# A change to a kernel

A Trainium2 kernel in raw Bass. Each change is traced through the code before it is run; then its result is given, and at the end why.

## The inputs

From the reference program:

~~~python
D_MODEL = 1024
BATCH = 1
SEQ = 128
DEPTH = 2
DEC_BATCH = 1
DEC_SEQ = 256
PAST_LEN = 128
GRID_W = 64
N_MIXERS = 2
N_RWKV_LAYERS = (DEPTH + 1) // 2
N_NA_LAYERS = DEPTH // 2
HEAD_DIM = 64
N_HEADS = D_MODEL // HEAD_DIM
DECAY_LORA = 64
ICLR_LORA = 64
GATE_LORA = 128
WIN_ROWS = 8
WIN_COLS = 16
N_GROUPS = 4
EXPERTS_PER_GROUP = 4
N_EXPERTS = N_GROUPS * EXPERTS_PER_GROUP
TOP_K_IN_GROUP = 2
D_EXPERT = 256
N_MOD = 6
NORM_EPS = 1e-6
GN_EPS = 64e-5
ATTN_BLOCK = 128
kernel_name = 'bidir_rwkv7_natten_hmoe_step'
~~~

The reference program's inputs, by name, type and shape:

~~~text
x_prompt: float32 [1, 128, 1024]
x_sample: float32 [1, 256, 1024]
c: float32 [1, 1024]
state_rwkv: float32 [1, 1, 2, 16, 64, 64]
cache_na_k: float32 [1, 1, 128, 16, 64]
cache_na_v: float32 [1, 1, 128, 16, 64]
c_ctx: float32 [1024]
norm_mix: float32 [2, 1024]
norm_ffn: float32 [2, 1024]
ada_w: float32 [2, 1024, 6144]
ada_b: float32 [2, 6144]
rwkv_mu: float32 [1, 6, 1024]
rwkv_w_r: float32 [1, 1024, 1024]
rwkv_w_k: float32 [1, 1024, 1024]
rwkv_w_v: float32 [1, 1024, 1024]
rwkv_w_o: float32 [1, 1024, 1024]
rwkv_w0: float32 [1, 2, 1024]
rwkv_w1: float32 [1, 2, 1024, 64]
rwkv_w2: float32 [1, 2, 64, 1024]
rwkv_a0: float32 [1, 2, 1024]
rwkv_a1: float32 [1, 2, 1024, 64]
rwkv_a2: float32 [1, 2, 64, 1024]
rwkv_g1: float32 [1, 1024, 128]
rwkv_g2: float32 [1, 128, 1024]
rwkv_k_k: float32 [1, 1024]
rwkv_k_a: float32 [1, 1024]
rwkv_r_k: float32 [1, 16, 64]
rwkv_lnx_g: float32 [1, 1024]
rwkv_lnx_b: float32 [1, 1024]
na_w_qkv: float32 [1, 1024, 3072]
na_w_o: float32 [1, 1024, 1024]
na_rpb: float32 [1, 16, 15, 31]
moe_w_grp: float32 [2, 1024, 4]
moe_b_grp: float32 [2, 4]
moe_w_exp: float32 [2, 1024, 16]
moe_b_exp: float32 [2, 16]
moe_w1: float32 [2, 16, 1024, 256]
moe_w3: float32 [2, 16, 1024, 256]
moe_w2: float32 [2, 16, 256, 1024]
final_norm: float32 [1024]
~~~

## The kernel

This version passes the check below. Parts that the changes do not touch are left out, as marked.

~~~python
from contextlib import ExitStack
import numpy as np
import concourse.bass as bass
from concourse import mybir
F32 = mybir.dt.float32
BF16 = mybir.dt.bfloat16
I32 = mybir.dt.int32
ALU = mybir.AluOpType
ACT = mybir.ActivationFunctionType
AX = mybir.AxisListType
P = 128
D = 1024
DC = D // P
# ... lines 14 to 16 left out
H, HD = 16, 64
NS = 6
PIECE = 2048
# ... lines 20 to 29 left out
LEVELS = (4, 5)
# ... lines 31 to 39 left out
S_Y, S_PF, S_PB, S_AF, S_AB, S_R, S_K, S_V, S_NKK = range(9)
NSLAB = 9
def constants():
    s = np.arange(P)
    same = (s[:, None] // HD) == (s[None, :] // HD)
    out = {
        "c_ident": np.eye(P),
        "c_mean": np.full((P, P), 1.0 / D),
        "c_block": same * 1.0,
    }
    hs = np.zeros((P, DC, H))
    for c in range(DC):
        for p in range(P):
            hs[p, c, 2 * c + p // HD] = 1.0
    out["c_headsum"] = hs.reshape(P, DC * H)
    out["c_headcast"] = np.ascontiguousarray(hs.transpose(2, 1, 0)).reshape(H, DC * P)
    reset = np.ones((P, NT, P + 1))
    reset[:, :, 0] = 0.0
    out["c_reset"] = reset.reshape(P, NT * (P + 1))
    earlier = s[:, None] < s[None, :]
    causal = np.zeros((P, 2, 2, P))
    causal[:, 0, 0], causal[:, 0, 1] = earlier, earlier | np.eye(P, dtype=bool)
    causal[:, 1, 0], causal[:, 1, 1] = earlier.T, earlier.T | np.eye(P, dtype=bool)
    out["c_causal"] = causal.reshape(P, 4 * P)
    level = np.zeros((P, 2, len(LEVELS), HD))
    for i, l in enumerate(LEVELS):
        m = 1 << l
        for d in range(2):
            early = [n for n in range(P) if (n // m) % 2 == d]
            for j, n in enumerate(early):
                for t in range(P):
                    level[t, d, i, j] = float(t // (2 * m) == n // (2 * m) and (t // m) % 2 != d)
    out["c_level"] = level.reshape(P, 2 * len(LEVELS) * HD)
    out["c_lower"] = np.tile(np.tril(np.ones((16, 16)), -1).reshape(1, 256), (P, 1))
    col = np.arange(GRID)
    start = np.clip(col - WIN_C // 2, 0, GRID - WIN_C)[:, None]
    cap = np.where((col[None] >= start) & (col[None] < start + WIN_C), 3e38, -BIG)
    out["c_cap"] = np.concatenate([cap[::-1], cap[::-1]])
    sel = np.zeros((P, 4))
    for g in range(4):
        sel[32 * g + np.arange(4), np.arange(4)] = 1.0
    out["c_sel"] = sel
    fold = np.zeros((P, NG + NE))
    for g in range(4):
        fold[32 * g + np.arange(NG + NE), np.arange(NG + NE)] = 1.0
    out["c_fold"] = fold
    out["c_order"] = np.tile(np.arange(EPG, 0, -1.0), (P, NT)).reshape(P, NT * EPG)
    out["c_count"] = np.concatenate([np.tile(s, (P, 1)), s[:, None] + P * np.arange(2 * NT) + 1,
                                     np.tile(BT * np.arange(1.0, THRESHOLDS + 1), (P, 1)),
                                     np.tile([float(b) for pair in PAIR for b in pair] + [-1.0], (P, 1))], 1)
    return {k: np.ascontiguousarray(v, dtype=np.float32) for k, v in out.items()}
class Kernel:
    def __init__(self, nc, a, ctx):
        self.nc, self.a, self.ctx = nc, a, ctx
        self.taken = 0
        self.arrival = []
        self.used = {}
        self.plan = []
        sb = self.sb
        self.slab = sb("slab", [P, NSLAB, SLAB])
        self.ring = sb("ring", [P, NS, PIECE])
        self.ws = sb("ws", [P, 2 * 4864])
        self.ident = sb("ident", [P, P])
        self.mean = sb("mean", [P, P])
        self.vec = sb("vec", [P, NV])
        self.mod = sb("mod", [P, 96, 2])
        self.silu_c = sb("silu_c", [P, DC, 34])
        self.sel = sb("sel", [P, 4])
        self.eps = sb("eps", [P, 1])
        self.omka = sb("omka", [P, DC])
        self.sgate = sb("sgate", [P, T])
        self.s0t = sb("s0t", [P, 2, DC, HD])
        self.ep0 = sb("ep0", [P, 2, DC, NT])
        self.epe = sb("epe", [P, 2, DC, NT])
        self.headsum = sb("headsum", [P, DC, H])
        self.causal = sb("causal", [P, 2, 2, P], BF16)
        self.level = sb("level", [P, 2, len(LEVELS), HD], BF16)
        self.lower = sb("lower", [P, 256])
        self.ones16 = self.slab[:, S_NKK, 0:88].bitcast(BF16)
        spare = self.slab[:, S_K:S_NKK + 1, DC * T:SLAB].bitcast(I32)
        self.overflow_rows = spare[:, 0, 0:OVER]
        self.block_tokens = spare[:, 1, 0:PAIRS]
        self.block_rows = spare[:, 2, 0:PAIRS]
# ... lines 123 to 128 stand in the diff
    def sb(self, name, shape, dt=F32):
        return self.ctx.enter_context(self.nc.sbuf_tensor(name, shape, dt))
    def sem(self, name):
        self.phase_sems.append(self.nc.alloc_semaphore(name=name))
        return self.phase_sems[-1]
    def block(self):
        def run(body):
            with self.nc.Block() as block:
                body(block)
            self.nc.clear_and_free_semaphores(self.phase_sems)
            self.nc.all_engine_barrier()
            self.phase_sems = []
        return run
    def act3(self, s):
        return self.slab[:, s, 0:DC * T].rearrange("p (c t) -> p c t", c=DC)
    def tok3(self, s):
        return self.slab[:, s, 0:NT * D].rearrange("p (n d) -> p n d", n=NT)
    def p4(self, s):
        return self.slab[:, s, :].rearrange("p (c n t) -> p c n t", c=DC, n=NT)
def cols(w, j):
    return w[:, j * 256:(j + 1) * 256].rearrange("(c p) n -> p c n", p=P)
def add_pieces(k):
    a = k.a
    def whole(src, parts=DC):
        return lambda slot: [(k.ring[:, slot, :].rearrange("p (c n) -> p c n", c=parts), src)]
    def lora_in(slot):
        w = k.ring[:, slot, :].rearrange("p (g c n) -> p g c n", g=2, c=DC)
        return ([(w[:, 0, :, 64 * d:64 * d + 64], a["rwkv_w1"][0, d].rearrange("(c p) n -> p c n", p=P))
                 for d in range(2)]
                + [(w[:, 1, :, 64 * d:64 * d + 64], a["rwkv_a1"][0, d].rearrange("(c p) n -> p c n", p=P))
                   for d in range(2)])
    def gate_in(slot):
        w = k.ring[:, slot, 0:D].rearrange("p (c n) -> p c n", c=DC)
        return [(w, a["rwkv_g1"][0].rearrange("(c p) n -> p c n", p=P))]
    def lora_out(slot):
        return [(k.ring[:, slot, 0:D], a["rwkv_w2"][0].rearrange("d r n -> (d r) n")),
                (k.ring[:, slot, D:2 * D], a["rwkv_a2"][0].rearrange("d r n -> (d r) n"))]
    def gate_out(slot):
# ... lines 167 to 173 stand in the diff
    plan += [lora_out] + [None] * NS + [gate_out] + [whole(cols(a["rwkv_w_o"][0], j)) for j in range(4)] + [None] * 8
    def block_piece(name, layer, b):
        def piece(slot):
            return [(k.ring[:, slot, :], a[name][layer][b].rearrange("(p c) n -> p (c n)", p=P))]
        return piece
    def experts(layer):
        return [block_piece(n, layer, b) for s, pair in enumerate(PAIR) if s != SIDE
                for n in ("moe_w1", "moe_w3", "moe_w2") for b in pair if b < NE]
    plan += experts(0)
    plan += [whole(cols(a["na_w_qkv"][0], j)) for j in range(12)]
    plan += [whole(cols(a["na_w_o"][0], j)) for j in range(4)] + [None] * 2 + experts(1)
    k.plan = plan
    raised = [0] * NS
    for n, piece in enumerate(plan):
        raised[n % NS] += 16 * len(piece(n % NS)) if piece else 0
        k.arrival.append(raised[n % NS])
def load_piece(k, eng, n, first=0):
    if n >= len(k.plan) or k.plan[n] is None:
        return
    slot, before = n % NS, n - NS
    while before >= first and k.plan[before] is None and before not in k.used:
        before -= NS
    if before >= first and before in k.used:
        sem, value = k.used[before]
        eng.wait_ge(sem, value)
    for dst, src in k.plan[n](slot):
        eng.dma_start(dst, src).then_inc(k.ring_in[slot], 16)
def load_side(k, eng, layer, pieces):
    for i in pieces:
        name, e = (("moe_w1", "moe_w3", "moe_w2")[i // 2], PAIR[SIDE][i % 2])
        eng.dma_start(k.side[i], k.a[name][layer][e].rearrange("(p c) n -> p (c n)", p=P)).then_inc(k.side_in, 16)
def take_piece(k, eng, n):
    eng.wait_ge(k.ring_in[n % NS], k.arrival[n])
    return k.ring[:, n % NS, :]
def prefetch(k, eng, first, last):
    for n in range(first + NS, last + NS):
        load_piece(k, eng, n, first)
def piece_cols(w):
    return w.rearrange("p (c n) -> p c n", c=DC)
def load_tokens(k, eng, dst, sem):
    eng.dma_start(dst[:, 0, :], k.a["x_prompt"][0]).then_inc(sem, 16)
    eng.dma_start(dst[:, 1:NT, :], k.a["x_sample"][0].rearrange("(n p) d -> p n d", p=P)).then_inc(sem, 16)
def phase_inputs(k):
    nc, a = k.nc, k.a
    consts_in, vec_in, x_in = k.sem("consts_in"), k.sem("vec_in"), k.sem("x_in")
# ... lines 219 to 225 stand in the diff
    pieces = NS
    rvecs = [("norm_mix", 0, 16), ("norm_ffn", 16, 16), ("final_norm", 32, 8), ("c", 40, 8), ("c_ctx", 48, 8),
             ("rwkv_mu", 56, 48), ("rwkv_k_k", 104, 8), ("rwkv_k_a", 112, 8), ("rwkv_r_k", 120, 8)]
    @k.block()
    def _(block):
        @block.sync
        def _(sp):
            sp.dma_start(k.ident[:], a["c_ident"]).then_inc(consts_in, 16)
            for n, at, m in rvecs[0:5]:
# ... lines 235 to 240 stand in the diff
            for n, at, m in rvecs[5:]:
                act.dma_start(rows[0][at:at + m, :], flat(a[n])).then_inc(vec_in, 16)
            for n, at, m in (("rwkv_w0", 0, 16), ("rwkv_a0", 16, 16), ("rwkv_lnx_g", 32, 8), ("rwkv_lnx_b", 40, 8)):
# ... lines 244 to 254 stand in the diff
            nc.scalar.activation(k.silu_c[:, :, 3:4], c2[:, :, 0:1], ACT.Silu).then_inc(sig_c, 1)
            act.wait_ge(x_t, 4)
            nc.scalar.copy(x3[:, 4:8, :], k.psum[:, 4:8, 0:T]).then_inc(x_half, 1)
        @block.gpsimd
        def _(pool):
# ... lines 260 to 268 stand in the diff
            pe.wait_ge(vec_in, 16 * 14)
            at = 0
            for r in rows:
                n = r.shape[0]
# ... lines 273 to 278 stand in the diff
                    pe.wait_ge(vec_ok, 1)
                for n in range(NT):
                    last = nc.tensor.transpose(k.psum[:, c, n * P:(n + 1) * P], xt[:, n, c * P:(c + 1) * P], k.ident[:])
                last.then_inc(x_t, 1)
        @block.vector
        def _(dve):
            dve.wait_ge(vec_t, 1)
            nc.vector.tensor_copy(k.vec[:], vp).then_inc(vec_ok, 1)
            dve.wait_ge(vec_ok, 1)
            nc.vector.tensor_scalar(k.omka[:], k.vec[:, V_KA:V_KA + 8], -1.0, 1.0, ALU.mult, ALU.add).then_inc(x_half, 1)
            dve.wait_ge(x_t, 8)
            nc.vector.tensor_copy(x3[:, 0:4, :], k.psum[:, 0:4, 0:T]).then_inc(x_half, 1)
def flat(ap):
    names = "abcdef"[:len(ap.shape)]
    s = " ".join(names)
    if len(ap.shape) > 1:
        ap = ap.rearrange(f"{s} -> ({s})")
    return ap.rearrange("(r q) -> r q", q=P)
class Norm:
    ACT_PART, POOL_PART, DVE_PART = (0, 2, 4, 6), (1, 3, 5), (7,)
    SQ = 5000
    def __init__(self, k, name, x_slab, h_slab, tmp_slab, v_gain, mod_at, banks):
        self.k, self.mod_at = k, mod_at
        names = ("squared", "added", "summed", "rooted", "inverted", "spread", "scaled", "gained", "moved")
        (self.squared, self.added, self.summed, self.rooted, self.inverted, self.spread, self.scaled, self.gained, self.moved) = (
            k.sem(f"{name}_{n}") for n in names)
        self.x, self.h, self.tmp = k.act3(x_slab), k.act3(h_slab), k.act3(tmp_slab)
        self.gain = k.vec[:, v_gain:v_gain + DC]
        self.ms, self.rstd = k.psum[:, banks[0], 0:NT], k.psum[:, banks[1], 0:T]
        at = self.SQ
        self.total, self.sq = k.ws[:, at:at + T], [k.ws[:, at + T * (i + 1):at + T * (i + 2)] for i in range(2)]
        at += 3 * T
        self.root, self.inverse = k.ws[:, at:at + NT], k.ws[:, at + 4:at + 4 + NT]
        self.warm = k.ws[:, at + 8:at + 9]
        self.gs = k.ws[:, at + 16:at + 32].rearrange("p (c s) -> p c s", s=2)
    def square(self, act, c):
        dst = self.total if c == 0 else self.sq[c % 2]
        if c >= 3:
            act.wait_ge(self.added, c - 2)
        self.k.nc.scalar.activation(dst, self.x[:, c, :], ACT.Square).then_inc(self.squared, 1)
    def add(self, dve, c):
        dve.wait_ge(self.squared, c + 1)
        if c > 1:
            dve.wait_ge(self.added, c - 1)
        self.k.nc.vector.tensor_tensor(self.total, self.total, self.sq[c % 2], ALU.add).then_inc(self.added, 1)
    def mean_of_total(self, pe, sums=DC - 1):
        pe.wait_ge(self.added, sums)
        for n in range(NT):
            last = self.k.nc.tensor.matmul(self.ms[:, n:n + 1], self.total[:, P * n:P * n + P], self.k.mean[:, 0:1],
                                           start=True, stop=True)
        last.then_inc(self.summed, 1)
    def mean_of(self, c, squares):
        for n in range(NT):
            last = self.k.nc.tensor.matmul(self.ms[:, n:n + 1], squares[:, P * n:P * n + P], self.k.mean[:, 0:1],
                                           start=c == 0 and n == 0, stop=c == DC - 1 and n == NT - 1)
        last.then_inc(self.summed, 1)
    def warm_root(self):
        self.k.nc.scalar.activation(self.warm, self.k.eps[:], ACT.Sqrt).then_inc(self.moved, 1)
    def take_root(self, act, sums):
        act.wait_ge(self.summed, sums)
        self.k.nc.scalar.activation(self.root, self.ms, ACT.Sqrt, bias=self.k.eps[:]).then_inc(self.rooted, 1)
    def invert(self, dve):
        dve.wait_ge(self.rooted, 1)
        self.k.nc.vector.reciprocal(self.inverse, self.root).then_inc(self.inverted, 1)
    def broadcast(self, pe):
        pe.wait_ge(self.inverted, 1)
        for n in range(NT):
            last = self.k.nc.tensor.matmul(self.rstd[:, P * n:P * n + P], self.inverse[:, n:n + 1].to_broadcast([P, P]), self.k.ident[:],
                                           start=True, stop=True)
        last.then_inc(self.spread, 1)
    def scale(self, dve):
        dve.wait_ge(self.spread, 1)
        for c in range(DC):
            self.k.nc.vector.tensor_tensor(self.tmp[:, c, :], self.x[:, c, :], self.rstd, ALU.mult).then_inc(self.scaled, 1)
    def gains(self):
        at = self.mod_at + DC
        self.k.nc.vector.scalar_tensor_tensor(self.gs, self.k.mod[:, at:at + DC, :], 1.0,
                                              self.gain.unsqueeze(2).to_broadcast([P, DC, 2]), ALU.add, ALU.mult).then_inc(self.gained, 1)
    def shift_act(self, act, part):
        act.wait_ge(self.gained, 1)
        for c in part:
            act.wait_ge(self.scaled, c + 1)
            for s, (t0, t1) in enumerate(((0, CTX), (CTX, T))):
                self.k.nc.scalar.activation(self.h[:, c, t0:t1], self.tmp[:, c, t0:t1], ACT.Identity,
                                            bias=self.k.mod[:, self.mod_at + c, s:s + 1], scale=self.gs[:, c, s:s + 1]).then_inc(self.moved, 1)
    def shift_on(self, eng, ops, part):
        eng.wait_ge(self.gained, 1)
        for c in part:
            eng.wait_ge(self.scaled, c + 1)
            for s, (t0, t1) in enumerate(((0, CTX), (CTX, T))):
                ops.tensor_scalar(self.h[:, c, t0:t1], self.tmp[:, c, t0:t1], self.gs[:, c, s:s + 1],
                                  self.k.mod[:, self.mod_at + c, s:s + 1], ALU.mult, ALU.add).then_inc(self.moved, 1)
    def scale_final(self, dve):
        dve.wait_ge(self.spread, 1)
        for c in range(DC):
            self.k.nc.vector.scalar_tensor_tensor(self.h[:, c, :], self.x[:, c, :], self.gain[:, c:c + 1], self.rstd,
                                                  ALU.mult, ALU.mult).then_inc(self.scaled, 1)
# ... lines 376 to 382 stand in the diff
    norm = Norm(k, "mix0", S_Y, S_PF, S_NKK, V_NMIX, 0, (2, 3))
    squares = k.act3(S_AF)
    @k.block()
    def _(block):
# ... lines 387 to 398 stand in the diff
                    norm.broadcast(pe)
            pe.wait_ge(copied, 1)
            for t in range(4):
                last = nc.tensor.transpose(k.psum[:, 1, P * t:P * t + P], rows[:, P * t:P * t + P], k.ident[:])
# ... lines 403 to 409 stand in the diff
            for g in range(4):
                nc.scalar.activation(squares[:, 2 * g:2 * g + 2, :], norm.x[:, 2 * g:2 * g + 2, :], ACT.Square).then_inc(norm.squared, 1)
            norm.take_root(act, 1)
            act.wait_ge(multiplied, DC)
            nc.scalar.copy(rows, k.psum[:, 0, :]).then_inc(copied, 1)
            norm.shift_act(act, (0, 1, 2))
        @block.gpsimd
        def _(pool):
            norm.shift_on(pool, nc.gpsimd, (3, 4))
        @block.vector
        def _(dve):
            for i, m in enumerate((4, 2)):
                dve.wait_ge(norm.squared, 4) if i == 0 else dve.wait_ge(norm.added, 1)
                nc.vector.tensor_tensor(squares[:, 0:m, :], squares[:, 0:m, :], squares[:, m:2 * m, :], ALU.add).then_inc(norm.added, 1)
            dve.wait_ge(norm.added, 2)
            nc.vector.tensor_tensor(norm.total, squares[:, 0, :], squares[:, 1, :], ALU.add).then_inc(norm.added, 1)
            norm.invert(dve)
            norm.scale(dve)
            dve.wait_ge(turned, 1)
            bias = k.vec[:, V_ADAB:V_ADAB + 16].rearrange("p (g t) -> p g t", g=4)
            nc.vector.tensor_tensor(k.mod[:, 0:16, :].rearrange("p (g t) s -> p g t s", g=4), acc,
                                    bias.unsqueeze(3).to_broadcast([P, 4, 4, 2]), ALU.add).then_inc(added, 1)
            dve.wait_ge(added, 1)
            norm.gains()
            norm.shift_on(dve, nc.vector, (5, 6, 7))
def phase_rwkv_project(k):
    nc = k.nc
    first = k.taken
    k.taken += 14
    mixed = k.sem("mixed")
    proj, read_out = k.sem("proj"), k.sem("proj_read")
    step = k.sem("shift_step")
    h, dx = k.act3(S_PF), k.act3(S_PB)
    mix = [k.act3(S_AF), k.act3(S_AB)]
# ... lines 444 to 449 stand in the diff
    @k.block()
    def _(block):
        @block.vector
        def _(dve):
            n = 0
            for t0, t1_ in ((0, CTX), (CTX, T)):
                nc.vector.tensor_tensor(dx[:, :, t0 + 1:t1_ - 1], h[:, :, t0:t1_ - 2], h[:, :, t0 + 2:t1_], ALU.add).then_inc(step, 1)
                nc.vector.tensor_copy(dx[:, :, t0:t0 + 1], h[:, :, t0 + 1:t0 + 2]).then_inc(step, 1)
                nc.vector.tensor_copy(dx[:, :, t1_ - 1:t1_], h[:, :, t1_ - 2:t1_ - 1]).then_inc(step, 1)
            dve.wait_ge(step, 6)
            for g in range(2):
                nc.vector.scalar_tensor_tensor(dx[:, 4 * g:4 * g + 4, :], dx[:, 4 * g:4 * g + 4, :], 0.5,
                                               h[:, 4 * g:4 * g + 4, :], ALU.mult, ALU.subtract).then_inc(step, 1)
            dve.wait_ge(step, 8)
            for i, mu in enumerate(MIX_ORDER):
                if i >= 2:
                    dve.wait_ge(proj, i - 1 if i < 5 else 11)
                for c in range(DC):
                    nc.vector.scalar_tensor_tensor(mix[i % 2][:, c, :], dx[:, c, :], k.vec[:, V_MU + 8 * mu + c:V_MU + 8 * mu + c + 1],
                                                   h[:, c, :], ALU.mult, ALU.add).then_inc(mixed, 1)
        @block.tensor
        def _(pe):
            for i in range(3):
                if i != 1:
                    piece = take_piece(k, pe, first + i // 2)
                w = piece_cols(piece[:, D * (i % 2):D * (i % 2) + D])
                for c in range(DC):
                    pe.wait_ge(mixed, 8 * i + c + 1)
                    last = nc.tensor.matmul(bank(i)[:, 0:T], w[:, c, :], mix[i % 2][:, c, :], start=c == 0, stop=c == DC - 1)
                last.then_inc(proj, 1)
            k.used[first], k.used[first + 1] = (proj, 2), (proj, 3)
            o = 3
            for i in range(3, 5):
                for j in range(4):
                    n = first + 2 + 4 * (i - 3) + j
                    w = piece_cols(take_piece(k, pe, n))
                    for m in range(2):
                        if o >= 8:
                            pe.wait_ge(read_out, o - 7)
                        for c in range(DC):
                            if j == 0 and m == 0:
                                pe.wait_ge(mixed, 8 * i + c + 1)
                            last = nc.tensor.matmul(bank(o)[:, 0:T], w[:, c, m * P:(m + 1) * P], mix[i % 2][:, c, :],
                                                    start=c == 0, stop=c == DC - 1)
                        last.then_inc(proj, 1)
                        o += 1
                    k.used[n] = (proj, o)
            for j in range(4):
                w = piece_cols(take_piece(k, pe, first + 10 + j))
                for n in range(NT):
                    pe.wait_ge(read_out, o - 7)
                    for c in range(DC):
                        if j == 0 and n == 0:
                            pe.wait_ge(mixed, 40 + c + 1)
                        last = nc.tensor.matmul(bank(o)[:, 0:256], mix[1][:, c, n * P:(n + 1) * P], w[:, c, :],
                                                start=c == 0, stop=c == DC - 1)
                    last.then_inc(proj, 1)
                    o += 1
                k.used[first + 10 + j] = (proj, o)
        @block.sync
        def _(sp):
            for n in range(first + NS - 2, first + NS):
                load_piece(k, sp, n, n)
            prefetch(k, sp, first, first + 14)
# ... lines 514 to 521 stand in the diff
            for d in range(2):
                for i in range(2):
                    act.dma_start(k.a["inverses"][d, i].rearrange("(u n) -> u n", u=4)[:, 0:P * P].rearrange("u (s t) -> s u t", t=P),
                                  zeros.rearrange("p (u t) -> p u t", u=4)).then_inc(zero_out, 16)
            act.wait_ge(proj, 1)
            nc.scalar.activation(t1, bank(0)[:, 0:T], ACT.Tanh).then_inc(read_out, 1)
            act.wait_ge(proj, 2)
            nc.scalar.copy(t2, bank(1)[:, 0:T]).then_inc(read_out, 1)
            act.wait_ge(proj, 3)
            nc.scalar.activation(k.sgate[:], bank(2)[:, 0:T], ACT.Sigmoid).then_inc(read_out, 1)
            o = 3
            for dst in (r3, k3):
                for c in range(DC):
                    act.wait_ge(proj, o + 1)
                    nc.scalar.copy(dst[:, c, :], bank(o)[:, 0:T]).then_inc(read_out, 1)
                    o += 1
            for j in range(4):
                for n in range(NT):
                    act.wait_ge(proj, o + 1)
# ... lines 541 to 546 stand in the diff
    k.taken += 1
    names = ("z_done", "z_read", "consts2_in", "scanned", "kk_scaled", "kk_squared", "kk_summed", "kk_copied", "kk_rooted",
             "kk_floored", "kk_inverse", "cast_done", "nkk_ok", "state_in", "state_turned", "state_ok", "edges_ok", "mid_ok",
             "centred", "edge_zero")
    (z_done, z_read, consts2, scanned, kk_scaled, kk_squared, kk_summed, kk_copied, kk_rooted, kk_floored, kk_inverse,
     cast_done, nkk_ok, state_in, state_turned, state_ok, edges_ok, mid_ok, centred, edge_zero) = (k.sem(n) for n in names)
    t1, t2 = k.ws[:, 0:T], k.ws[:, T:2 * T]
    reset = k.ws[:, 768:768 + NT * (P + 1)]
    cast = k.ws[0:H, 1160:1160 + D].rearrange("h (c p) -> h c p", c=DC)
    norm2, norm, inverse = (k.ws[0:H, 2200 + T * i:2200 + T * i + T] for i in range(3))
    mid = [k.ws[:, 3356 + 24 * d:3356 + 24 * d + 24] for d in range(2)]
    state = k.ws[0:HD, 3410:3410 + 2 * D]
    k3, kk, sq = k.act3(S_K), k.act3(S_NKK), k.act3(S_AF)
    rates = k.p4(S_Y)
    def z_bank(d, c):
        return k.psum[:, 3 * d + c % 3, 0:T]
    @k.block()
    def _(block):
        @block.tensor
        def _(pe):
            w = take_piece(k, pe, first)
            def outer(i, src):
                for d in range(2):
                    rows = slice(HD * d, HD * d + HD)
                    for c in range(DC):
                        o = 16 * i + 8 * d + c
                        if c >= 3:
                            pe.wait_ge(z_read, o - 2)
                        elif i:
                            pe.wait_ge(z_read, 8 * (2 * i + d - 1))
                        nc.tensor.matmul(z_bank(d, c), w[rows, D * i + c * P:D * i + c * P + P], src[rows, :],
                                         start=True, stop=True).then_inc(z_done, 1)
            outer(0, t1)
            pe.wait_ge(consts2, 32)
            for c in range(DC):
                pe.wait_ge(kk_squared, c + 1)
                last = nc.tensor.matmul(k.psum[0:H, 6, 0:T], k.headsum[:, c, :], sq[:, c, :], start=c == 0, stop=c == DC - 1)
            last.then_inc(kk_summed, 1)
            outer(1, t2)
            k.used[first] = (z_done, 32)
            pe.wait_ge(z_read, 32)
            pe.wait_ge(state_in, 16)
            for d in range(2):
                for c in range(DC):
                    last = nc.tensor.transpose(k.psum[:, d, HD * c:HD * c + HD], state[:, D * d + c * P:D * d + c * P + P],
                                               k.ident[0:HD, 0:HD])
            last.then_inc(state_turned, 1)
            pe.wait_ge(kk_inverse, 1)
            for c in range(DC):
                if c >= 4:
                    pe.wait_ge(nkk_ok, c - 3)
                nc.tensor.matmul(k.psum[:, 2 + c % 4, 0:T], cast[:, c, :], inverse, start=True, stop=True).then_inc(cast_done, 1)
        @block.sync
        def _(sp):
            sp.dma_start(reset, k.a["c_reset"]).then_inc(consts2, 16)
            sp.dma_start(k.ws[0:H, 1160:1160 + D], k.a["c_headcast"]).then_inc(consts2, 16)
            sp.dma_start(state.rearrange("i (e h j) -> i e h j", e=2, h=H),
                         k.a["state_rwkv"][0, 0].rearrange("e h i j -> i e h j")).then_inc(state_in, 16)
            for i in range(4):
                load_ada(k, sp, i)
            prefetch(k, sp, first, first + 1)
        @block.scalar
        def _(act):
            act.wait_ge(edge_zero, 1)
            for d in range(2):
                if d == 1:
                    act.wait_ge(scanned, 8)
                for c in range(DC):
                    act.wait_ge(z_done, 8 * d + c + 1)
                    nc.scalar.activation(rates[:, c, :, 1:P + 1], z_bank(d, c).rearrange("p (n t) -> p n t", n=NT),
                                         ACT.Sigmoid, bias=k.vec[:, V_W0 + 8 * d + c:V_W0 + 8 * d + c + 1]).then_inc(z_read, 1)
            for c in range(DC):
                act.wait_ge(kk_scaled, c + 1)
                nc.scalar.activation(sq[:, c, :], kk[:, c, :], ACT.Square).then_inc(kk_squared, 1)
            act.wait_ge(kk_summed, 1)
            for d in range(2):
                dst = k.act3((S_AF, S_AB)[d])
                for c in range(DC):
                    act.wait_ge(z_done, 16 + 8 * d + c + 1)
                    nc.scalar.activation(dst[:, c, :], z_bank(d, c), ACT.Sigmoid,
# ... lines 627 to 635 left out
        def _(dve):
# ... lines 637 to 640 left out
            for d in range(2):
                p = k.slab[:, (S_PF, S_PB)[d], :].rearrange("p (c t) -> p c t", c=DC)
                src = k.slab[:, S_Y, :].rearrange("p (c t) -> p c t", c=DC)
# ... lines 644 to 646 left out
            for d in range(2):
                p = k.slab[:, (S_PF, S_PB)[d], :].rearrange("p (n t) -> p n t", t=P + 1)
# ... lines 649 to 660 left out
            for d, (e, n) in enumerate(((k.ep0, 1), (k.epe, 2))):
                nc.vector.tensor_tensor(k.s0t[:, d, :, :], k.psum[:, d, :].rearrange("p (c i) -> p c i", c=DC),
                                        e[:, d, :, n:n + 1].to_broadcast([P, DC, HD]), ALU.mult).then_inc(state_ok, 1)
# ... lines 664 to 668 left out
def load_ada(k, eng, i):
    n, half = divmod(i, 2)
    layer, j = ADA[n]
    src = k.a["ada_w"][layer].rearrange("(c p) n -> p c n", p=P)[:, 4 * half:4 * half + 4, 512 * j:512 * j + 512]
    eng.dma_start(k.ring[:, ADA_SLOTS[i % 4], :].rearrange("p (c n) -> p c n", c=4), src).then_inc(k.ada_in[i % 4], 16)
def phase_scan(k):
    nc = k.nc
    WORDS = 4864
    k.taken += NS
# ... lines 678 to 688 left out
    LV = len(LEVELS)
# ... lines 690 to 700 left out
    class Dir:
# ... lines 702 to 736 left out
        def halves(self, x, level):
            return x.rearrange("p u (b h m) -> p u b h m", h=2, m=1 << level)
# ... lines 739 to 747 left out
    def _(block):
        @block.tensor
        def _(pe):
# ... lines 751 to 794 left out
            def select(m):
                pe.wait_ge(ada_ok, m + 1)
                for t in range(4):
                    last = nc.tensor.matmul(k.psum[:, 2, 4 * t:4 * t + 4], D2[0].rows[:, P * t:P * t + P], k.sel[:],
# ... lines 799 to 805 left out
            for step, q in ROUNDS:
# ... lines 807 to 824 left out
                for i, l in enumerate(LEVELS):
# ... lines 826 to 933 left out
        def _(act):
# ... lines 935 to 966 left out
            for step, q in ROUNDS:
# ... lines 968 to 980 left out
                for i, l in enumerate(LEVELS):
# ... lines 982 to 1004 left out
        def _(dve):
# ... lines 1006 to 1013 left out
            def scaled_rest(d, q, n, odd, r):
# ... lines 1015 to 1017 left out
                res, key = (k.act3(i)[:, bass.ds(2 * q, 2), toks] for i in (S_R, S_K))
# ... lines 1019 to 1031 left out
            def masked(r, d, i):
# ... lines 1033 to 1036 left out
                for part, cols in ((slice(0, P), b.late), (b.early, b.early)):
                    mask = k.causal[part, d, :, cols].unsqueeze(1).to_broadcast([part.stop - part.start, 4, 2, 64])
# ... lines 1039 to 1048 left out
            for step, q in ROUNDS:
# ... lines 1050 to 1058 left out
                for i, l in enumerate(LEVELS):
                    for d, b in enumerate(D2):
                        dve.wait_ge(t_done[d], LV * r + i + 1)
                        src = k.psum[:, b.bank, 0:256].rearrange("p (u b m) -> p u b m", u=4, m=1 << l)
                        mask = k.level[:, d, i, :].rearrange("p (b m) -> p b m", m=1 << l)
# ... lines 1064 to 1110 left out
        def _(pool):
# ... lines 1112 to 1116 left out
            def solve(r):
# ... lines 1118 to 1133 left out
                lower = k.lower[0:64].rearrange("p (i j) -> p i j", i=16)
                nc.gpsimd.tensor_tensor(solution, small, lower, ALU.mult).then_inc(solved, 1)
                nc.gpsimd.tensor_tensor(solution_t, small.rearrange("p i j -> p j i"), lower.rearrange("p i j -> p j i"),
# ... lines 1137 to 1146 left out
            for step, q in ROUNDS:
                odd = q % 2
                r = 4 * step + q
                for d, b in enumerate(D2):
                    n = TILE[step][d]
                    pool.wait_ge(y_ok[d], 2 * r + 2)
                    nc.gpsimd.tensor_copy(b.v.rearrange("p c e n -> p (c e n)"),
                                          k.tok3(S_V)[:, n, bass.ds(256 * q, 256)]).then_inc(staged[d], 1)
# ... lines 1155 to 1171 left out
        def _(sp):
# ... lines 1173 to 1220 left out
            for n in range(k.taken, k.taken + 4):
# ... lines 1222 to 1228 left out
def phase_rwkv_out(k):
    nc = k.nc
    first = k.taken
    k.taken += 13
# ... lines 1233 to 1244 left out
    af, ab, r3, k3, v3, xt, x = (k.act3(S_AF), k.act3(S_AB), k.act3(S_R), k.act3(S_K), k.tok3(S_V), k.tok3(S_NKK), k.act3(S_AB))
    @k.block()
    def _(block):
        @block.tensor
        def _(pe):
# ... lines 1250 to 1265 left out
            for c in range(DC):
                pe.wait_ge(y_squared, c + 1)
                last = nc.tensor.matmul(k.psum[0:H, 2, 0:T], k.headsum[:, c, :], sq[:, c, :], start=c == 0, stop=c == DC - 1)
# ... lines 1269 to 1280 left out
            g2 = take_piece(k, pe, first)
# ... lines 1282 to 1290 left out
            k.used[first] = (g_done, 8)
            for o in range(DC):
                if o % 2 == 0:
                    w = piece_cols(take_piece(k, pe, first + 1 + o // 2))
# ... lines 1295 to 1303 left out
                k.used[first + 1 + o // 2] = (o_done, o + 1)
# ... lines 1305 to 1308 left out
        def _(sp):
# ... lines 1310 to 1312 left out
            prefetch(k, sp, first - NS + 4, first)
# ... lines 1314 to 1350 left out
        def _(dve):
            nc.vector.tensor_scalar(omka2, k.omka[:], 2.0, None, ALU.mult).then_inc(omka2_ok, 1)
            dve.wait_ge(omka2_ok, 1)
            for c in range(DC):
                dve.wait_ge(mean_done, c + 1)
                nc.vector.scalar_tensor_tensor(y[:, c, :], k.psum[:, c % 2, 0:T], -1.0 / HD, y[:, c, :], ALU.mult, ALU.add).then_inc(less_mean, 1)
# ... lines 1357 to 1369 left out
            nc.vector.tensor_scalar(var, k.psum[0:H, 2, 0:T], 1.0 / HD, GN_EPS, ALU.mult, ALU.add).then_inc(var_eps, 1)
# ... lines 1371 to 1403 left out
def phase_router(k, layer, h_slab):
# ... lines 1405 to 1449 left out
    def _(block):
# ... lines 1451 to 1458 left out
        def _(pe):
# ... lines 1460 to 1480 left out
            for n in range(NT):
                for m in range(n + 1):
                    nc.tensor.matmul(k.psum[:, 7, NE * n:NE * n + NE], k.causal[:, 0, 0, :] if m == n else ones,
# ... lines 1484 to 1589 left out
def phase_moe(k, layer, x_slab, name, v_gain, mod_at):
    nc, a = k.nc, k.a
    first = k.taken
    ringed = [(s, kind, g) for s, pair in enumerate(PAIR) if s != SIDE for kind in range(3) for g, b in enumerate(pair) if b < NE]
    k.taken += len(ringed)
# ... lines 1595 to 1598 left out
    over_in = [k.sem(f"moe{layer}_over_in{i}") for i in range(NS)]
# ... lines 1600 to 1603 left out
    got = [k.tok3(S_K), k.tok3(S_V)]
# ... lines 1605 to 1614 left out
    rows = [k.slab[:, S_R, D * i:D * i + D] for i in range(2)]
    cols_ = [k.slab[:, S_Y, D * i:D * i + D].rearrange("p (c s) -> p c s", c=DC) for i in range(2)]
    ys = [k.slab[:, i, 2 * D:3 * D] for i in (S_Y, S_R)]
# ... lines 1618 to 1627 left out
    def taken(pe, s, kind, g):
        if (s, kind, g) in ringed:
            return take_piece(k, pe, first + ringed.index((s, kind, g)))
        i = side_at(s, kind, g)
        if s == SIDE:
            pe.wait_ge(k.side_in, 16 * NS * (layer + 1))
# ... lines 1634 to 1636 left out
    def spent(s, kind, g, event):
        if (s, kind, g) in ringed:
            k.used[first + ringed.index((s, kind, g))] = event
# ... lines 1640 to 1642 left out
    def _(block):
        @block.tensor
        def _(pe):
# ... lines 1646 to 1654 left out
            def inner(s):
                pe.wait_ge(turn_read, 2 * s + 2)
                for kind in range(2):
                    if kind:
                        pe.wait_ge(*((hid_ok, s) if s else (last_ok, 1)))
                    w = [piece_cols(taken(pe, s, kind, g)) for g in groups(s)]
# ... lines 1661 to 1677 left out
            def outer(s):
                w = [taken(pe, s, 2, g).rearrange("p (f n) -> p f n", f=2) for g in groups(s)]
# ... lines 1680 to 1722 left out
        def _(sp):
            prefetch(k, sp, first, first + len(ringed) - 3)
# ... lines 1725 to 1729 left out
            for n in range(first + len(ringed) - 3, first + len(ringed)):
                load_piece(k, sp, n + NS, first)
# ... lines 1732 to 1848 left out
def phase_qkv(k):
    nc, a = k.nc, k.a
    first = k.taken
    k.taken += 12
# ... lines 1853 to 1857 left out
    h, q3, k3, v3 = k.act3(S_Y), k.act3(S_PF), k.act3(S_PB), k.tok3(S_V)
# ... lines 1859 to 1862 left out
    slabs = k.slab[:, S_R:S_K + 1, :].rearrange("p s n -> p (s n)")
    bias = slabs[:, 0:H * 6 * GRID].rearrange("p (h e n) -> p h e n", h=H, e=6)
    k_tok, v_tok = k.slab[:, S_NKK, 0:D], k.slab[:, S_NKK, D:2 * D]
    kc = k.slab[:, S_NKK, 2 * D:3 * D].rearrange("p (c t) -> p c t", c=DC)
# ... lines 1867 to 1869 left out
    def _(block):
        @block.tensor
        def _(pe):
            o = 0
            for j in range(12):
                w = piece_cols(take_piece(k, pe, first + j))
# ... lines 1876 to 1885 left out
                k.used[first + j] = (proj, o)
# ... lines 1887 to 1897 left out
        def _(sp):
            sp.dma_start(k_tok, a["cache_na_k"][0, 0].rearrange("t h d -> t (h d)")).then_inc(ctx_in, 16)
            sp.dma_start(v_tok, a["cache_na_v"][0, 0].rearrange("t h d -> t (h d)")).then_inc(ctx_in, 16)
            prefetch(k, sp, first, first + 12)
# ... lines 1902 to 1907 left out
        def _(act):
# ... lines 1909 to 1919 left out
            for o in range(28):
                act.wait_ge(proj, o + 1)
                if o < 8:
                    nc.scalar.mul(q3[:, o, CTX:T].rearrange("p (r n) -> p r n", n=GRID),
                                  bank(o)[:, CTX:T].rearrange("p (r n) -> p r n", n=GRID)[:, :, ::-1], HD ** -0.5).then_inc(q_lat, 1)
                    nc.scalar.mul(q3[:, o, 0:CTX], bank(o)[:, 0:CTX], HD ** -0.5).then_inc(read_out, 1)
# ... lines 1926 to 1942 left out
def phase_attention(k):
# ... lines 1944 to 1946 left out
    q3, k3, v3, ot = k.act3(S_PF), k.act3(S_PB), k.tok3(S_V), k.act3(S_Y)
    slabs = k.slab[:, S_R:S_K + 1, :].rearrange("p s n -> p (s n)")
    bias = slabs[:, 0:H * 6 * GRID].rearrange("p (h n) -> p h n", h=H)
    v_ctx = k.slab[:, S_NKK, D:2 * D]
    kc = k.slab[:, S_NKK, 2 * D:3 * D].rearrange("p (c t) -> p c t", c=DC)
# ... lines 1952 to 2125 left out
def phase_na_out(k):
    nc = k.nc
    first = k.taken
    k.taken += 6
# ... lines 2130 to 2133 left out
    def _(block):
        @block.tensor
        def _(pe):
            for m in range(DC):
                if m % 2 == 0:
                    w = piece_cols(take_piece(k, pe, first + m // 2))
# ... lines 2140 to 2145 left out
                k.used[first + m // 2] = (done, m + 1)
# ... lines 2147 to 2206 left out
INPUTS = ["x_prompt", "x_sample", "c", "state_rwkv", "cache_na_k", "cache_na_v", "c_ctx", "norm_mix", "norm_ffn",
          "ada_w", "ada_b", "rwkv_mu", "rwkv_w_r", "rwkv_w_k", "rwkv_w_v", "rwkv_w_o", "rwkv_w0", "rwkv_w1", "rwkv_w2",
# ... lines 2209 to 2211 left out
OUTPUTS = [("y_prompt", (1, CTX, D)), ("y_sample", (1, LAT, D)), ("new_state", (1, 1, 2, H, HD, HD)),
           ("new_k", (1, 1, CTX, H, HD)), ("new_v", (1, 1, CTX, H, HD))]
# ... lines 2214 to 2255 left out
~~~

## The check

Each version is built for the chip and then run in the instruction-level simulator with its race detector on. The run must end, and the outputs must be finite and agree with the reference within bounds. A version can fail by a data race, a semaphore race, a deadlock, NaN or inf, wrong values, a read of memory that it has not written, or a refusal by the build. The simulator fills memory that was never written with NaN and refuses most reads of bytes that still belong to an earlier tile. The race detector takes semaphore waits and drains, with what follows from them, as order. Queue order serves between TensorE's matmuls and transposes, except in the row-tile case below; on another engine it does not order a compute instruction's write after an earlier compute instruction's read, whatever the distance. It also counts as data races, when nothing orders them, two engines on one PSUM bank and 32-partition quadrant, reads included; two matmuls from different row tiles of one tiling mode into one bank and quadrant; and two Pool instructions in which different Q7 cores both read or both write the same 16 partitions, the cores being counted from each operand's start partition. A wait on an engine's compute instruction covers its earlier compute instructions. Most reads of SBUF or PSUM bytes last written under another tensor's name are refused, padding included.

## Change 1, to the kernel above

~~~diff
--- before.py
+++ after.py
@@ -123,6 +123,8 @@
         self.psum = ctx.enter_context(nc.psum_tensor("psum", [P, 8, 512], F32))
         self.side = [self.slab[:, i, D:D + PIECE] for i in (S_PB, S_AF, S_K, S_V, S_NKK, S_PF)]
         self.side_in = nc.alloc_semaphore(name="side_in")
+        self.head_in = [nc.alloc_semaphore(name=f"head_in{i}") for i in range(2)]
+        self.head = [self.slab[:, i, 0:PIECE] for i in (S_K, S_V)]
         self.ring_in = [nc.alloc_semaphore(name=f"ring_in{i}") for i in range(NS)]
         self.phase_sems = []
         self.ada_in = [nc.alloc_semaphore(name=f"ada_in{i}") for i in range(4)]
@@ -167,7 +169,7 @@
         return [(k.ring[:, slot, 0:D], a["rwkv_g2"][0])]
     def ada_rows(c):
         return lambda slot: [(k.ring[:, slot, :], a["ada_w"][0, P * c:P * c + P, 0:PIECE])]
-    plan = [ada_rows(c) for c in range(DC)]
+    plan = [ada_rows(c) for c in range(NS)]
     plan += [lora_in, gate_in]
     for n in ("rwkv_w_r", "rwkv_w_k", "rwkv_w_v"):
         plan += [whole(cols(a[n][0], j)) for j in range(4)]
@@ -219,7 +221,6 @@
     vec_t, vec_ok, x_t, x_half = k.sem("vec_t"), k.sem("vec_ok"), k.sem("x_t"), k.sem("x_half")
     sig_c, masks_in = k.sem("sig_c"), k.sem("masks_in")
     rows = [k.ws[0:n, 128 * i:128 * i + 128] for i, n in enumerate((128, 48, 96))]
-    masks = k.ws[:, 512:512 + 4 * P + 2 * len(LEVELS) * HD]
     xt = k.tok3(S_R)
     x3 = k.act3(S_Y)
     vp = k.psum[:, 0, 0:NV]
@@ -235,6 +236,8 @@
                 sp.dma_start(rows[0][at:at + m, :], flat(a[n])).then_inc(vec_in, 16)
             for n in range(pieces):
                 load_piece(k, sp, n)
+            for c in range(NS, DC):
+                sp.dma_start(k.head[c - NS], a["ada_w"][0, P * c:P * c + P, 0:PIECE]).then_inc(k.head_in[c - NS], 16)
         @block.scalar
         def _(act):
             load_tokens(k, act, xt, x_in)
@@ -244,11 +247,6 @@
                 act.dma_start(rows[1][at:at + m, :], flat(a[n])).then_inc(vec_in, 16)
             act.dma_start(rows[2], flat(a["ada_b"])).then_inc(vec_in, 16)
             act.dma_start(k.mean[:], a["c_mean"]).then_inc(masks_in, 16)
-            act.dma_start(k.sel[:], a["c_sel"]).then_inc(masks_in, 16)
-            act.dma_start(k.headsum[:], a["c_headsum"].rearrange("p (c h) -> p c h", c=DC)).then_inc(masks_in, 16)
-            act.dma_start(k.lower[:], a["c_lower"]).then_inc(masks_in, 16)
-            act.dma_start(masks[:, 0:4 * P], a["c_causal"]).then_inc(masks_in, 16)
-            act.dma_start(masks[:, 4 * P:], a["c_level"]).then_inc(masks_in, 16)
             act.wait_ge(vec_ok, 1)
             c2 = k.vec[:, V_C:V_C + 16].rearrange("p (s c) -> p c s", s=2)
             nc.scalar.activation(k.silu_c[:, :, 2:3], c2[:, :, 1:2], ACT.Silu).then_inc(sig_c, 1)
@@ -260,9 +258,6 @@
             nc.gpsimd.memset(k.silu_c[:, :, 0:2], 0.0).then_inc(sig_c, 1)
             nc.gpsimd.memset(k.silu_c[:, :, 4:34], 0.0).then_inc(sig_c, 1)
             nc.gpsimd.memset(k.eps[:], EPS).then_inc(sig_c, 1)
-            pool.wait_ge(masks_in, 96)
-            nc.gpsimd.tensor_copy(k.causal[:].rearrange("p d k t -> p (d k t)"), masks[:, 0:4 * P]).then_inc(sig_c, 1)
-            nc.gpsimd.tensor_copy(k.level[:].rearrange("p d l t -> p (d l t)"), masks[:, 4 * P:]).then_inc(sig_c, 1)
         @block.tensor
         def _(pe):
             pe.wait_ge(consts_in, 16)
@@ -273,6 +268,7 @@
                 last = nc.tensor.transpose(vp[:, at:at + n], r, k.ident[0:n, 0:n])
                 at += n
             last.then_inc(vec_t, 1)
+            pe.wait_ge(masks_in, 16)
             pe.wait_ge(x_in, 32)
             for c in range(DC - 1, -1, -1):
                 if c == 0:
@@ -376,7 +372,7 @@
 def phase_ada(k):
     nc = k.nc
     first = k.taken
-    k.taken += DC
+    k.taken += NS
     multiplied, copied, turned, added = (k.sem(f"ada_{n}") for n in ("multiplied", "copied", "turned", "added"))
     rows = k.ws[:, 0:512]
     acc = k.psum[:, 1, :].rearrange("p (t g x) -> p g t x", t=4, g=4)[:, :, :, 0:2]
@@ -387,12 +383,17 @@
         @block.tensor
         def _(pe):
             for c in range(DC):
-                w = take_piece(k, pe, first + c)
+                if c < NS:
+                    w = take_piece(k, pe, first + c)
+                else:
+                    pe.wait_ge(k.head_in[c - NS], 16)
+                    w = k.head[c - NS]
                 for g in range(4):
                     last = nc.tensor.matmul(k.psum[32 * g:32 * g + 32, 0, :], k.silu_c[:, c, 2:34], w[:, 512 * g:512 * g + 512],
                                             start=c == 0, stop=c == DC - 1)
                 last.then_inc(multiplied, 1)
-                k.used[first + c] = (multiplied, c + 1)
+                if c < NS:
+                    k.used[first + c] = (multiplied, c + 1)
                 if c == 4:
                     norm.mean_of_total(pe, 3)
                 if c == 5:
@@ -403,7 +404,7 @@
             last.then_inc(turned, 1)
         @block.sync
         def _(sp):
-            prefetch(k, sp, first, first + DC - 2)
+            prefetch(k, sp, first, first + NS - 2)
         @block.scalar
         def _(act):
             norm.warm_root()
@@ -444,6 +445,7 @@
     r3, k3, v3 = k.act3(S_R), k.act3(S_K), k.tok3(S_V)
     t1, t2 = k.ws[:, 0:T], k.ws[:, T:2 * T]
     zeros, zero_ok, zero_out = k.slab[:, S_NKK, 0:512], k.sem("zero_ok"), k.sem("zero_out")
+    masks, masks_in, tables_in, masks_ok = k.ws[:, 2000:2000 + 4 * P + 2 * len(LEVELS) * HD], k.sem("late_masks_in"), k.sem("tables_in"), k.sem("masks_ok")
     MIX_ORDER = [1, 4, 5, 0, 2, 3]
     def bank(o):
         return k.psum[:, o % 8, :]
@@ -514,8 +516,16 @@
         @block.gpsimd
         def _(pool):
             nc.gpsimd.memset(zeros, 0.0).then_inc(zero_ok, 1)
+            pool.wait_ge(masks_in, 32)
+            nc.gpsimd.tensor_copy(k.causal[:].rearrange("p d k t -> p (d k t)"), masks[:, 0:4 * P]).then_inc(masks_ok, 1)
+            nc.gpsimd.tensor_copy(k.level[:].rearrange("p d l t -> p (d l t)"), masks[:, 4 * P:]).then_inc(masks_ok, 1)
         @block.scalar
         def _(act):
+            act.dma_start(masks[:, 0:4 * P], k.a["c_causal"]).then_inc(masks_in, 16)
+            act.dma_start(masks[:, 4 * P:], k.a["c_level"]).then_inc(masks_in, 16)
+            act.dma_start(k.sel[:], k.a["c_sel"]).then_inc(tables_in, 16)
+            act.dma_start(k.headsum[:], k.a["c_headsum"].rearrange("p (c h) -> p c h", c=DC)).then_inc(tables_in, 16)
+            act.dma_start(k.lower[:], k.a["c_lower"]).then_inc(tables_in, 16)
             act.wait_ge(zero_ok, 1)
             act.dma_start(k.a["y_rows"].rearrange("(p a) (b n) -> p (a b) n", p=P, n=512),
                           zeros.unsqueeze(1).to_broadcast([P, 4 * T // P, 512])).then_inc(zero_out, 16)
@@ -541,6 +551,7 @@
                     nc.scalar.copy(v3[:, n, 256 * j:256 * j + 256], bank(o)[:, 0:256]).then_inc(read_out, 1)
                     o += 1
             act.wait_ge(zero_out, 80)
+            act.wait_ge(tables_in, 48)
 def phase_rwkv_rates(k):
     nc = k.nc
     first = k.taken
~~~

### Trace

1. Hunks, in order.
 - Init: adds semaphores `head_in[0..1]` and views `head` = `slab[:, S_K, 0:2048]` and `slab[:, S_V, 0:2048]`.
 - `add_pieces`: `plan` starts with NS = 6 `ada_rows` pieces instead of 8, so every later piece index falls by 2.
 - `phase_inputs`: drops the `masks` view, five ACT loads and two Pool copies. SP gains two head loads. PE gains `pe.wait_ge(masks_in, 16)`.
 - `phase_ada`: `k.taken += NS`. For c = 6, 7 PE reads `head`. Prefetch ends at `first + NS - 2`.
 - `phase_rwkv_project`: `masks` at ws 2000 to 2768, semaphores `masks_in`, `tables_in` and `masks_ok`, five ACT loads, two Pool copies and a final ACT wait of 48.

2. Head buffers. SP writes `slab[:, 6, 0:2048]` and `slab[:, 7, 0:2048]` in `phase_inputs`. That phase otherwise uses S_R (`xt`, slab 5) and S_Y (`x3`, slab 0). `phase_ada` uses S_Y, S_PF, S_NKK and S_AF. Does anything overwrite the heads before PE reads them? The next printed writers are `k3` and `v3` in project, after ada's block barrier. PE has waited `k.head_in[c - NS]` at 16 by then. Each semaphore gets one DMA and is not in `phase_sems`, so no clear meets it. The width fits: `tok3` already reaches 3072 in a slab. The slices `512 * g` reach 2048 at g = 3. Closed.

3. `masks_in` in inputs. Only the `c_mean` load still raises it, by 16, and PE waits for 16 before the block ends and the semaphore is cleared. `sig_c` loses two increments, but no printed line of `phase_inputs` waits on it, and its remaining writes are used in later blocks. Closed.

4. The moved tables. The masks take 4·128 + 2·2·64 = 768 words at ws 2000. Project's other ws use is `t1, t2` at 0 to 768. The Norm scratch starts at 5000. Pool waits `masks_in` at 32, which is both DMAs in full, then reads SBUF and writes bf16 SBUF tensors, with no PSUM. The Trainium skill's DMA page says that only the full count means the data has landed. Here all 32 are required.
 The tables: 3 loads give 48, and ACT waits 48 at its end. The first printed `headsum` use is in rates, and `sel`, `lower`, `causal` and `level` appear in scan, after the project block. Rates writes `cast` and `norm2` over part of ws 2000 to 2768, but after the barrier. Closed.

5. Ring in ada. Pieces 0 to 5 fill slots 0 to 5. `prefetch(k, sp, 0, 4)` loads n = 6, 7, 8, 9. For n = 6 (`lora_in`, slot 0), `before` = 0 and the wait is `(multiplied, 1)`. For n = 9 it is `(multiplied, 4)`. The DC matmul groups raise `multiplied` to 8, which ACT's `wait_ge(multiplied, DC)` still reaches.
 Arrival for piece 6 is 16 + 4·16 = 80 on `ring_in[0]`, matching its four transfers.

6. Ring in project, `first` = 6. The loop `range(first + NS - 2, first + NS)` loads n = 10, 11 into slots 4, 5, with `first` = n and so no wait. Pieces 4 and 5 were read in ada, before the barrier. Then `prefetch(6, 20)` takes n = 12 to 25. n = 12 goes to slot 0 after `(proj, 2)`, n = 13 to slot 1 after `(proj, 3)`, and the last w_v piece n = 19 to slot 1 after piece 13's event.
 n = 20 is `lora_out`: 6 + 2 + 12 = 20, slot 20 % 6 = 2, after piece 14's event. n = 21 to 25 are None. `k.taken` becomes 20, so the next phase takes piece 20. Indices agree; no deadlock.

7. Rates, `first` = 20. PE runs `w = take_piece(k, pe, first)` and reads ring slot 2 in `outer(0, t1)` and `outer(1, t2)`, 32 matmuls. SP meanwhile runs `for i in range(4): load_ada(k, sp, i)`. Its destination is `k.ring[:, ADA_SLOTS[i % 4], :]`, all 2048 words of a slot. Neither the loop nor `load_ada` has a wait. Does any of these slots equal `lora_out`'s?

8. The value of `ADA_SLOTS` is among the left-out lines, and the diff does not alter it. The old layout bounds it. Before the change `lora_out` was piece 8 + 2 + 12 = 22, slot 22 % 6 = 4, and the same unguarded loads ran beside the same reads. That version passes, so slot 4 is not in `ADA_SLOTS`. Four loads have four semaphores `ada_in[i % 4]`, and two unordered loads into one slot would collide, so the four slots are distinct.
 They are therefore four of {0, 1, 2, 3, 5}. Slot 2 is absent only for the set {0, 1, 3, 5}. Every other choice, such as 0 to 3, includes the slot where `lora_out` now sits.

9. Would the barrier before rates help? It orders project's engine reads before the ada loads, but PE's reads of `lora_out` lie in rates itself. PE waits only on `ring_in[2]` for piece 20. SP's ada DMA raises `ada_in`, and nothing makes SP wait on `z_done`. The DMA write into slot 2 and the matmul reads of slot 2 are thus unordered. The `lora_out` DMA itself is also awaited only by PE in rates, so two writes into the slot are unordered as well. The Trainium skill's DMA page says that two DMAs through one queue are not ordered without a completion wait.

10. Later ring pieces. `gate_out` moves from index 29 (slot 5) to 27 (slot 3). The w_o pieces move from 30..33 (slots 0 to 3) to 28..31 (slots 4, 5, 0, 1). Scan loads four of them in `range(k.taken, k.taken + 4)`, formerly slots 5, 0, 1, 2, now 3, 4, 5, 0. Its guards are left out, so no verdict rests there, though the same shift also makes those guards suspect. In the out phase n = first + 4 = 31 now lands in slot 1.

11. Weighing. The head buffers, the moved masks and the semaphore counts close. The shift of two in the ring plan moves `lora_out` from a slot that the ada loads had to avoid to slot 2, which four of the five possible slot sets contain. The SP loads then write it while PE reads it, with no order between them. That is a data race in the rates phase, before wrong decay rates could reach an output. The residual doubt is the hidden tuple being {0, 1, 3, 5}. The forecast is a data race on ring slot 2.

Verdict before the run: it fails with a data race (chance of passing: 13 in 100).

### Result

The version failed with a data race.

~~~text
RaceCondition: Single-core race (core 0)
WRITE(ring) without proper synchronization with prior op READ(ring) which is PE instruction #318, but this WRITE is only synchronized with PE instructions through #317. The current op is SDMA packets on HWDGE queue of SP (qSPDynamicHW) engines 0,1,2,3,4,5,6,7,8,9,10,11,12,13,14,15 (#39 on engine 0).
Prior Instruction I-861 :  PE Matmult wait:S[ring_in2]>=80 out=[dt.float32@psum_set:[[4096, 128], [1, 384]]] in=[dt.float32@ws_set:[[9728, 64], [1, 384]], dt.float32@ring_set+4096:[[12288, 64], [1, 128]]] start_tensor_calc=True stop_tensor_calc=True tile_size=(64, 128) tile_position=(0, 0)  update:S[z_done]++1
Current Instruction I-975 :  SP DMACopy out=[dt.float32@ring_set+4096:[[12288, 128], [512, 4], [1, 512]]] in=[dt.float32@ada_w_set+3148288:[[6144, 128], [786432, 4], [1, 512]]] queue=qSPDynamicHW mode=Copy oob_is_err=True cce_op=AluOpType.bypass single_packet=False ant_dge_precooked=True  update:S[ada_in3]+=16
~~~

## Trying a fix

Steps 7 to 9 found it. `ring_set+4096` is slot 2, the write raises `ada_in3`, so `ADA_SLOTS[3]` is 2; the read raises `z_done` on `lora_out`. Repair must restore every later index; two `None` pieces do so, with `k.taken` and the prefetch range following.

~~~diff
--- before.py
+++ after.py
@@ -170,5 +170,5 @@
     def ada_rows(c):
         return lambda slot: [(k.ring[:, slot, :], a["ada_w"][0, P * c:P * c + P, 0:PIECE])]
-    plan = [ada_rows(c) for c in range(NS)]
+    plan = [ada_rows(c) for c in range(NS)] + [None] * (DC - NS)
     plan += [lora_in, gate_in]
     for n in ("rwkv_w_r", "rwkv_w_k", "rwkv_w_v"):
@@ -373,5 +373,5 @@
     nc = k.nc
     first = k.taken
-    k.taken += NS
+    k.taken += DC
     multiplied, copied, turned, added = (k.sem(f"ada_{n}") for n in ("multiplied", "copied", "turned", "added"))
     rows = k.ws[:, 0:512]
@@ -405,5 +405,5 @@
         @block.sync
         def _(sp):
-            prefetch(k, sp, first, first + NS - 2)
+            prefetch(k, sp, first, first + DC - 2)
         @block.scalar
         def _(act):
~~~

`lora_out` returns to index 22, slot 4, and the scan pieces return to 29 to 32. Ada skips 6 and 7, then loads 8 to 11 after `multiplied` 3 to 6. Project loads 12 and 13 into slots 0 and 1 after the barrier. Arrival totals are rebuilt from the plan, so they stay matched. The heads and late masks remain. The risk left is an unprinted use of the head slabs or mask words, which is unlikely. Chance of passing: 92 in 100.

The patched version passed the check.

The pass confirms that the three edits together restore a working ring layout; the patched version was not run on a chip. The patch cures the overlap and adds no wait. The heads and late masks stay, while the shorter numbering goes, and slots 0 and 1 take no new piece during ada. "Repair must restore every later index" is too strong: for the reported race `lora_out` had only to be kept apart from the ada writes, by slot or by a wait.

## Why change 1 failed

The case turns on a rule taken from the message and the code: a DMA write into a ring slot needs order after the engine reads of that slot, and no wait in the loads' block gives it. Before the change placement alone protected these lines, with `lora_out` in slot 4. A chip would be exposed as well: the Trainium skill's architecture page says engines synchronize only through semaphores.

The trace in hindsight. Steps 7 and 8 decided it, and they hold: the unguarded ada loads, and `lora_out` moving to slot 2. Step 8 rested on the left-out `ADA_SLOTS`, inferring four distinct slots without slot 4. One of the five possible sets omits slot 2, and the message removes that doubt. Step 9's second hazard, the `lora_out` DMA against the ada DMA in one slot, is not named by the message and was not run by itself; the patched version lacks it. Step 10's doubt about the scan guards rested on left-out lines and stays open for the failing layout; the patched version restores the old slots 5, 0, 1, 2. The heads and late masks of steps 2 to 4 stand in the patched version.

To carry over. When a change adds or removes entries in a plan whose slot is the index modulo the ring size, recompute the slot of every later piece, and compare it with loads that write fixed slots of the same ring without a wait.
